# A change to a kernel

A Trainium2 kernel in raw Bass. Each change is traced through the code before it is run; then its result is given, and at the end why.

## The inputs

From the reference program:

~~~python
D_MODEL = 1024
BATCH = 1
SEQ = 1024
DEPTH = 1
CHUNK = 64
N_META = 16
HEAD_DIM = 64
SB_HEADS = 8
SWA_HEADS = 8
SWA_KV_HEADS = 2
SWA_GROUP = SWA_HEADS // SWA_KV_HEADS
SB_WIDTH = SB_HEADS * HEAD_DIM
SWA_WIDTH = SWA_HEADS * HEAD_DIM
SWA_KV_WIDTH = SWA_KV_HEADS * HEAD_DIM
MIX_WIDTH = SB_WIDTH + SWA_WIDTH
IN_WIDTH = 3 * SB_WIDTH + SWA_WIDTH + 2 * SWA_KV_WIDTH
IN_SPLITS = (SB_WIDTH, 2 * SB_WIDTH, 3 * SB_WIDTH, 3 * SB_WIDTH + SWA_WIDTH,
             3 * SB_WIDTH + SWA_WIDTH + SWA_KV_WIDTH)
SB_BLOCK = 128
WINDOW = 128
WINDOW_CHUNKS = WINDOW // CHUNK
ROPE_THETA = 10000.0
PEER_HEADS = 8
PEER_N_KEYS = 128
PEER_N_EXPERTS = PEER_N_KEYS * PEER_N_KEYS
PEER_KEY_DIM = 128
PEER_HALF = PEER_KEY_DIM // 2
PEER_TOPK = 16
PEER_TOKEN_BLOCK = 128
RMS_EPS = 1e-6
kernel_name = 'hybrid_stickbreak_swa_sink_peer_block'
_drawn_inputs = setup_inputs
def setup_inputs(seed: int = 0) -> dict:
    key = jax.random.key(seed)
    ks = jax.random.split(key, 16)
    f32 = jnp.float32
    nrm = lambda k, shape, s: jax.random.normal(k, shape, f32) * s
    return {
        'x': nrm(ks[0], (BATCH, SEQ, D_MODEL), 1.0),
        'meta_tokens': nrm(ks[1], (N_META, D_MODEL), 1.0),
        'ln_mix': 1.0 + nrm(ks[2], (DEPTH, D_MODEL), 0.02),
        'w_in': nrm(ks[3], (DEPTH, D_MODEL, IN_WIDTH), D_MODEL ** -0.5),
        'sb_out_norm': 1.0 + nrm(ks[4], (DEPTH, SB_WIDTH), 0.02),
        'swa_out_norm': 1.0 + nrm(ks[5], (DEPTH, SWA_WIDTH), 0.02),
        'sinks': nrm(ks[6], (DEPTH, SWA_HEADS), 0.5),
        'w_out': nrm(ks[7], (DEPTH, MIX_WIDTH, D_MODEL), MIX_WIDTH ** -0.5),
        'ln_ffn': 1.0 + nrm(ks[8], (DEPTH, D_MODEL), 0.02),
        'peer_query': nrm(ks[9], (DEPTH, D_MODEL, PEER_HEADS * PEER_KEY_DIM), D_MODEL ** -0.5),
        'peer_sub_keys': nrm(ks[10], (DEPTH, PEER_HEADS, 2, PEER_N_KEYS, PEER_HALF), PEER_HALF ** -0.5),
        'expert_u': nrm(ks[11], (DEPTH, PEER_N_EXPERTS, D_MODEL), D_MODEL ** -0.5),
        'expert_v': nrm(ks[12], (DEPTH, PEER_N_EXPERTS, D_MODEL), 0.1),
        'final_norm': 1.0 + nrm(ks[13], (D_MODEL,), 0.02),
    }
def setup_inputs(seed=0):
    import zlib
    import numpy as np
    out = dict(_drawn_inputs(seed))
    spreads = {}
    factors = {'sb_out_norm': 17.387,
     'swa_out_norm': 16.875,
     'sinks': 8.0,
     'ln_ffn': 30.244,
     'final_norm': 7.559}
    for name, (base, spread) in spreads.items():
        noise = np.random.default_rng([zlib.crc32(name.encode()), seed]).standard_normal(out[name].shape)
        drawn = base * np.exp(spread * noise) if base else spread * noise
        out[name] = __import__('jax').numpy.asarray(drawn.astype(out[name].dtype))
    for name, factor in factors.items():
        out[name] = (out[name] * factor).astype(out[name].dtype)
    return out
~~~

## The kernel

This version passes the check below. Parts that the changes do not touch are left out, as marked.

~~~python
from contextlib import ExitStack
import numpy as np
import concourse.bass as bass
from concourse import mybir
F32 = mybir.dt.float32
U32 = mybir.dt.uint32
ALU = mybir.AluOpType
ACT = mybir.ActivationFunctionType
AX = mybir.AxisListType
P = 128
D = 1024
SEQ = 1024
# ... lines 13 to 16 left out
DC = D // P
NT = SEQ // P
# ... lines 19 to 27 left out
NKEYS = 128
NEXP = NKEYS * NKEYS
TOPK = 16
PH = 8
K = PH * TOPK
NEG = -1e30
NB = 9
GRP = 2
NG = K // GRP
# ... lines 37 to 63 left out
LOGS, SOFT, LATER = 2, 4, 4
# ... lines 65 to 87 left out
QA, KA, QB, VA, KV = range(5)
# ... lines 89 to 92 left out
NF = len(FRONT_KINDS)
# ... lines 94 to 96 left out
NH = NF + 3
# ... lines 98 to 109 left out
STREAM_GROUPS = ([0, 1, 2, 4, 6, 7, 8, 9, 12, 20, 22, 24, 33, 36, 39]
                 + [NG * b + n for b in (1, 2) for n in (0, 1, 4, 5, 8, 9, 17, 18, 21, 22, 25, 26, 33, 35, 43, 45, 51, 53)])
STREAM_AT = {n: NH + k for k, n in enumerate(STREAM_GROUPS)}
STREAM_BLOCKS = 3
# ... lines 114 to 118 left out
PARTS = [((0, 1), (1, 2), (2, 4), (4, 6), (6, 8))] + [((0, 4), (4, 8))] * (NT - 1)
def part_number(t, i):
    return sum(len(parts) for parts in PARTS[:t]) + i + 1
ONE_MORE, NARROW, WIDE = 43, 56, STREAM_BLOCKS * NG
RING = [8, 7, 0, 4, 5, 6, 2, 3]
SLOT, BEFORE, _free = [], [], list(RING)
for _G in range(NT * K):
# ... lines 126 to 132 left out
    _free.append(SLOT[-1])
# ... lines 134 to 139 stand in the diff
C_GAIN = C_WM + 2 * WIN
C_LNM = C_GAIN + 8
C_ID64 = C_LNM + DC
C_LNF = C_ID64 + HALF
C_FN = C_LNF + DC
C_ALL = C_FN + DC
class Own:
    def __init__(self, engine, semaphore):
        self.engine, self.semaphore, self.n = engine, semaphore, 0
    def link(self, instruction):
        self.n += 1
        instruction.then_inc(self.semaphore, 1)
        self.engine.wait_ge(self.semaphore, self.n)
    def settle(self):
        if self.n:
# ... lines 155 to 161 stand in the diff
        def sem(name):
            return ctx.enter_context(nc.semaphore(name))
        def scratch(name, shape):
            return nc.dram_tensor(name, shape, F32, kind="Internal").ap()
        def parts(region, sizes):
            at, views = 0, []
            for words in sizes:
                views.append(region[:, at:at + words])
                at += words
            return views
        def grid(view, a):
            return view.rearrange("p (a n) -> p a n", a=a)
        ps = ctx.enter_context(nc.psum_tensor("ps", [P, 8, 512], F32))
        cst = sb("cst", C_ALL)
        ident = cst[:, C_ID:C_ID + P]
# ... lines 177 to 184 left out
        lnmix = cst[:, C_LNM:C_LNM + DC]
# ... lines 186 to 192 stand in the diff
        xt_of[0], xt_of[1] = parts(r_uv, [D, D])
# ... lines 194 to 201 left out
        r_wo = sb("r_wo", DC * D)
        wout = grid(r_wo[:, :], DC)
# ... lines 204 to 210 stand in the diff
        wchunk = ([grid(r_wo[:, D * u:D * u + D], DC) for u in range(DC)]
# ... lines 212 to 229 left out
        half = TOPK // 2 * NC
# ... lines 231 to 249 left out
        gates, gn3 = (g0, g1), grid(gn, PH)
        idxf3 = grid(idxf, PH)
        idx = (idx0.bitcast(U32), idx1.bitcast(U32))
# ... lines 253 to 264 left out
        q_first, (k_first_v,) = grid(hnn, PAIRS), parts(r_wk[:, TOP_AT:], [PAIRS * (GW + META)])
# ... lines 266 to 271 stand in the diff
            return sum(CHUNK_HOME[a] == CHUNK_HOME[c] for a in range(c + 1))
# ... lines 273 to 276 left out
        mx, nmx, se, rs, rden = (small[:, 4 + 8 * i:12 + 8 * i] for i in range(5))
        r2 = small[:, 44:46]
        r3 = small[:, 46:48]
        r4 = small[:, 48:50]
# ... lines 281 to 289 left out
        lq_dram = scratch("lq_dram", [P, PAIRS, SEQ])
# ... lines 291 to 296 stand in the diff
        x_in = [sem(f"x_in{i}") for i in range(NT + 1)]
        squared, scaled, turned, xT_ready = sem("squared"), sem("scaled"), sem("turned"), sem("xT_ready")
        v_summed, v_kept, zeroed = sem("v_summed"), sem("v_kept"), sem("zeroed")
        side_out, v_out, kf_out = sem("side_out"), sem("v_out"), sem("kf_out")
        chunk_in = [sem(f"chunk_in{i}") for i in range(NF + 2)]
# ... lines 302 to 321 left out
        mix_done, h2_ready, h2_squared, hn_ready = (
            sem("mix_done"), sem("h2_ready"), sem("h2_squared"), sem("hn_ready"))
        hnT_done, hnT_kept, qT_done, qT_kept, key_done, key_kept = (
            sem("hnT_done"), sem("hnT_kept"), sem("qT_done"), sem("qT_kept"), sem("key_done"),
            sem("key_kept"))
        gate_in, gate_exp, routed = sem("gate_in"), sem("gate_exp"), sem("routed")
        rows_in = [sem(f"rows_in{i}") for i in range(NB)]
# ... lines 329 to 341 stand in the diff
            eng.sem_inc(passed[name], 1)
# ... lines 343 to 345 left out
        def _(sp_eng):
# ... lines 347 to 409 left out
            for s in range(NS + 1):
# ... lines 411 to 423 left out
                if s == 13:
# ... lines 425 to 433 left out
                    for c in range(DC):
                        e.dma_start(wq[:, c, :], w_query[:, c, :]).then_inc(wq_in, 16)
                if s == 21:
                    gate(e, "sp", mix_done, 4)
                    stored(NF)
# ... lines 439 to 444 stand in the diff
                        i = STREAM_AT[n]
# ... lines 446 to 452 left out
            def late_moves(b, first):
# ... lines 454 to 468 left out
                for n, (u, last) in enumerate(LATE_LOADS[first]):
# ... lines 470 to 473 left out
                    if n == 2:
                        if pairs == 2:
                            if b < STREAM_BLOCKS:
# ... lines 477 to 482 stand in the diff
                        e.dma_start(grid(lkv[m], 2), lkv_dram[:, pair_of(i), j // 2, :, :].rearrange("p o k c -> p (o k) c")
# ... lines 484 to 497 left out
                if b < STREAM_BLOCKS:
# ... lines 499 to 512 stand in the diff
                if b < NT - 1:
# ... lines 514 to 517 left out
                    late_moves(b, LATE_OF[b])
# ... lines 519 to 528 stand in the diff
            g = nc.gpsimd
# ... lines 530 to 558 left out
            def gathers_of(b, late=None):
                for k in range(K):
# ... lines 561 to 570 left out
                    elif G < K:
                        if SLOT[G] == 2:
# ... lines 573 to 581 stand in the diff
                                late_add(b, late, u)
# ... lines 583 to 585 left out
        def _(act):
# ... lines 587 to 589 left out
            def log_exp_table():
                act.sem_inc(passed["act"], 1)
                a.preload_act_table_set("natural_log_exp_and_others")
            def rsqrt_of(r, sums, n):
                link(a.activation(r, sums, ACT.Ln, scale=1.0 / n, bias=epscol[0:r.shape[0], :]))
                return a.activation(r, r, ACT.Exp, scale=-0.5)
# ... lines 596 to 783 left out
                  26: ("keys", 0), 28: ("qT", 1), 30: ("keys", 1), 50: ("gexp", 0)}
# ... lines 785 to 795 stand in the diff
            def experts_of(b, more, late=None):
                for n in range(NG):
                    act.wait_ge(dotted, K * b + GRP * (n + 1))
                    link(a.activation(actv[:, GRP * n:GRP * n + GRP], actv[:, GRP * n:GRP * n + GRP], ACT.Gelu))
                    act.wait_ge(gid_ready, NG * b + n + 1)
                    for k in range(GRP * n, GRP * n + GRP):
                        a.activation(uv[:, SLOT[K * b + k], 0:HALF], gid[(NG * b + n) % 3][:, k % GRP, :], ACT.Copy,
# ... lines 803 to 814 stand in the diff
                            late_weights(b, late, u)
# ... lines 816 to 822 left out
        def _(dve):
# ... lines 824 to 830 left out
            def polish(r, sums, n):
                rows, w = r.shape
                m, q = (newton[0:rows, w * i:w * i + w] for i in range(2))
                v.tensor_scalar(m, sums, 1.0 / n, EPS, ALU.mult, ALU.add)
                link(v.tensor_tensor(q, r, r, ALU.mult))
                link(v.tensor_tensor(q, q, m, ALU.mult))
                link(v.tensor_scalar(q, q, -0.5, 1.5, ALU.mult, ALU.add))
                link(v.tensor_tensor(r, r, q, ALU.mult))
# ... lines 839 to 901 left out
            def spread(into, of, n0, n1):
                for q in range(GRP):
                    for j in range(GRP):
                        last = v.tensor_copy(
                            into[HALF * q:HALF * q + HALF, n0:n1].rearrange("p (m j) -> p m j", j=GRP)[:, :, j],
                            of[HALF * j:HALF * j + HALF, n0:n1].rearrange("p (m q) -> p m q", q=GRP)[:, :, q])
                return last
# ... lines 909 to 955 left out
            def tile_step(step, t):
# ... lines 957 to 980 left out
                elif step == "norm":
                    dve.wait_ge(exp_ready, t + 1)
                    link(v.tensor_tensor(rden, rs, se, ALU.add))
                    link(v.reciprocal(rden, rden))
# ... lines 985 to 990 stand in the diff
# ... lines 991 to 1014 left out
                elif step == "h2":
# ... lines 1016 to 1020 left out
                    v.scalar_tensor_tensor(out=hg, in0=ps[:, 4:6, :], scalar=r2[:, 1:2], in1=hg,
                                           op0=ALU.mult, op1=ALU.add).then_inc(h2_ready, 1)
# ... lines 1023 to 1029 stand in the diff
                                               in1=ps[:, 4 + part.start:4 + part.stop, :], op0=ALU.mult, op1=ALU.mult
# ... lines 1031 to 1049 left out
                elif step[0] == "routed":
                    h0, h1 = PARTS[t][step[1]]
                    heads = slice(h0, h1)
                    dve.wait_ge(gate_exp, part_number(t, step[1]))
                    link(v.tensor_reduce(gsum[:, heads], gn3[:, heads, :], AX.X, ALU.add))
# ... lines 1055 to 1061 stand in the diff
                    top16(topv, topi, s_all, (step[1], PH + step[1]))
# ... lines 1063 to 1080 left out
                elif step[0] == "best":
# ... lines 1082 to 1087 stand in the diff
                    tile_step(("look", step[1]), t)
# ... lines 1089 to 1109 left out
            for s in range(max(at0) + 1):
# ... lines 1111 to 1118 left out
                if s in at0:
# ... lines 1120 to 1126 left out
                    else:
# ... lines 1128 to 1145 stand in the diff
                    if n == TOPK // GRP * h0:
                        dve.wait_ge(routed, part_number(b, i))
# ... lines 1148 to 1152 left out
            def experts_of(b, more, late=None):
# ... lines 1154 to 1159 left out
                for n in range(NG + 1):
                    if n < NG:
# ... lines 1162 to 1176 stand in the diff
                        v.tensor_copy(h2cur[:, :], hs).then_inc(h2_copied, 1)
# ... lines 1178 to 1193 left out
        def _(pe):
# ... lines 1195 to 1361 left out
            def late_weigh(b, first, u):
# ... lines 1363 to 1367 left out
                gate(pe, "pe", lw_ready, unit_base(b, first) + u + 1)
# ... lines 1369 to 1377 stand in the diff
                if step == "gain":
# ... lines 1379 to 1381 left out
                elif step == "turn":
# ... lines 1383 to 1395 left out
                    t_.matmul(ps[:, 6, :], perm, qb_v, start=True, stop=True).then_inc(turn_done, 1)
                elif step == "scores":
# ... lines 1398 to 1404 stand in the diff
                            rows = slice(HD * h, HD * h + HD)
# ... lines 1406 to 1546 left out
            def experts_of(b, more, late=None):
                for n in range(NG):
# ... lines 1549 to 1556 left out
                    for i in range(2):
                        for j in range(GRP):
                            slot = SLOT[K * b + GRP * n + j]
                            last = t_.matmul(ps[HALF * j:HALF * j + HALF, i, :], uv[:, slot, 0:HALF],
# ... lines 1561 to 1576 stand in the diff
                    if late is not None:
                        for u in late_units(late, n - LATER):
                            late_later(b, late, u)
                        for u in late_units(late, n - WEIGHTS[late] - 1):
# ... lines 1581 to 1586 stand in the diff
    f = np.float32
# ... lines 1588 to 1597 left out
    part = np.concatenate([[0] * META, [1] * CHUNK, [2] * CHUNK, [3] * CHUNK])[None, :]
# ... lines 1599 to 1605 left out
    half = HD // 2
# ... lines 1607 to 1611 left out
def kernel(x, meta_tokens, ln_mix, w_in, sb_out_norm, swa_out_norm, sinks, w_out, ln_ffn, peer_query,
# ... lines 1613 to 1617 left out
    w_in, w_out = np.asarray(w_in)[0], np.asarray(w_out)[0]
# ... lines 1619 to 1622 left out
    w_chunks = np.stack([rows(m[:, P * i:P * i + P]) for m in (qa, ka, qb, va) for i in range(PAIRS)] + [rows(kb), rows(vb)])
    w_out = np.concatenate([w_out[:width], w_out[width:][order]])
    gains = np.concatenate([np.asarray(sb_out_norm)[0], np.asarray(swa_out_norm)[0][order]])
    consts = constants()
# ... lines 1627 to 1630 left out
    keys_t = np.asarray(peer_sub_keys)[0].transpose(1, 3, 0, 2).reshape(P, PH, NKEYS)
    given = [
        ("x", np.asarray(x)[0]), ("meta", np.asarray(meta_tokens)), ("w_chunks", w_chunks),
        ("w_v", rows(np.concatenate([m[:, w * i:w * i + w] for i in range(PAIRS) for m, w in ((va, P), (vb, FAR))], axis=1))), ("consts", consts),
# ... lines 1635 to 1640 stand in the diff
    for name, array in given:
        arrays["in_" + name] = np.ascontiguousarray(array)
        args.append(nc.dram_tensor("in_" + name, array.shape, F32, kind="ExternalInput").ap())
# ... lines 1644 to 1647 left out
~~~

## The check

Each version is built for the chip and then run in the instruction-level simulator with its race detector on. The run must end, and the outputs must be finite and agree with the reference within bounds. A version can fail by a data race, a semaphore race, a deadlock, NaN or inf, wrong values, a read of memory that it has not written, or a refusal by the build. The simulator fills memory that was never written with NaN and refuses most reads of bytes that still belong to an earlier tile.

## Change 1, to the kernel above

~~~diff
--- before.py
+++ after.py
@@ -134,6 +134,45 @@
     BEFORE.append(max((at for at in range(max(0, _G - NB), _G) if SLOT[at] == SLOT[_G]), default=None))
 VISIT = [SLOT[:G + 1].count(slot) for G, slot in enumerate(SLOT)]
 TILES = [0, 1, NT] + list(range(2, NT))
+NA = 16
+CUT = (NKEYS - NA) * NKEYS
+DENSE = (4, 5, 6)
+ND = len(DENSE)
+DT = ND * P
+DB = 4
+UNIT = 8
+NU_OF = P // UNIT
+CHUNK_U = 512 // (NA * UNIT)
+DOT_BANKS = (4, 5)
+ACT_BANKS, DVE_BANKS = (6, 3), (7, 2)
+STEP = 4
+SHARE = 16
+DOTS_AT = 30
+TABLE_SPLIT_AT, TABLE_TURN_AT, TABLE_KEEP_AT = (56, 58, 60), 62, 63
+ACT_STEPS_AT = {h: h for h in range(P // STEP)}
+DVE_UNITS_AT = {u: u for u in range(2 * NU_OF)}
+ACT_COUNTS_AT = {h + 1: h for h in range(P // STEP)}
+ACT_SHARES_AT = {4 * j: j for j in range(P // SHARE)}
+DVE_COUNTS_AT = {u + 1: u for u in range(2 * NU_OF)}
+COUNTED = CHUNK_U * UNIT
+ACT_TIMES_AT = {COUNTED // STEP * (m + 1) + 1: m for m in range(P // COUNTED)}
+DVE_TIMES_AT = {CHUNK_U * m + CHUNK_U + 1: m for m in range(2 * NU_OF // CHUNK_U)}
+SUMS_AT = [35 + 13 * v // 16 for v in range(2 * NA)]
+CLOSE_ADD_AT, CLOSE_SQUARE_AT, CLOSE_SCALE_AT = 61, 62, 63
+def dense_of(t):
+    return DENSE.index(t)
+def finished_before(t):
+    return sum(x not in DENSE for x in range(t))
+GAINS = []
+for _b in range(NT):
+    if _b and _b - 1 not in DENSE:
+        GAINS.append(("out", _b - 1))
+    GAINS.append(("ffn", _b + 1 if _b else 0))
+    if _b == 0:
+        GAINS.append(("ffn", 1))
+GAINS = GAINS[:-1] + [("out", NT - 1)]
+def gain_number(kind, t):
+    return GAINS.index((kind, t)) + 1
 C_ID, C_TRI, C_ONES, C_M01, C_MNEG, C_PERM = (P * i for i in range(6))
 C_IOTA = 6 * P
 C_WM = C_IOTA + NC
@@ -155,7 +194,7 @@
             self.engine.wait_ge(self.semaphore, self.n)
             self.engine.sem_clear(self.semaphore)
             self.n = 0
-def block_program(nc, x, meta, w_chunks, w_v, consts, rope_cs, w_out, sinks, w_query, keys_t, experts, out):
+def block_program(nc, x, meta, w_chunks, w_v, consts, rope_cs, w_out, sinks, w_query, keys_t, experts, dense_u, counts, out):
     with ExitStack() as ctx:
         def sb(name, words):
             return ctx.enter_context(nc.sbuf_tensor(name, [P, words], F32))
@@ -186,7 +225,8 @@
         ident64 = cst[:, C_ID64:C_ID64 + HALF]
         stage_v = sb("stage", D)
         oa_v = sb("oa", 2 * PAIRS * P)
-        keysT = grid(sb("keysT", PH * NKEYS), PH)
+        keysT_v = sb("keysT", PH * NKEYS)
+        keysT = grid(keysT_v, PH)
         r_uv = sb("r_uv", NB * 2 * D)
         uv = grid(r_uv[:, :], NB)
         xt_of = {}
@@ -204,7 +244,8 @@
         r_wq = sb("r_wq", DC * D)
         wq = grid(r_wq[:, :], DC)
         wv = r_wq[:, 0:DC * VW].rearrange("p (c i n) -> p c i n", c=DC, i=PAIRS)
-        stream_chunk = grid(sb("stream_chunk", D)[:, :], DC)
+        stream_chunk_v = sb("stream_chunk", D)
+        stream_chunk = grid(stream_chunk_v[:, :], DC)
         hnrep_v = sb("hnrep", GRP * D)
         hnrep = grid(hnrep_v[:, :], GRP)
         h2cur = sb("h2cur", D)
@@ -266,6 +307,25 @@
         k_first = grid(k_first_v, PAIRS)
         stage = [stage_v[:, GW * u:GW * u + GW] for u in range(STB)]
         kb_first = r_wk[:, TOP_AT + 2 * 256 + 2 * PH * NC + 512 + 2 * K:TOP_AT + 2 * 256 + 2 * PH * NC + 512 + 4 * K]
+        late_act_v, turned_v, counts_v, numbers_v, table0_v = parts(
+            r_wo[:, :], [NA * DT, 3 * ND * P, P + NA, P, 3 * P])
+        late_act = grid(late_act_v, NA)
+        turned_of = [grid(turned_v[:, 3 * P * i:3 * P * i + 3 * P], 3) for i in range(ND)]
+        key_iota, block_iota = counts_v[:, 0:P], counts_v[:, P:P + NA]
+        numbers = numbers_v.bitcast(U32)
+        late_hnT_v, dense_v, table1_v, table2_v = parts(r_wq[:, :], [DC * DT, DB * D, 3 * P, 3 * P])
+        late_hnT = grid(late_hnT_v, DC)
+        dense = [dense_v[:, D * u:D * u + D] for u in range(DB)]
+        table_of = [grid(view, 3) for view in (table0_v, table1_v, table2_v)]
+        marks = [view.rearrange("p (k n) -> p k n", k=UNIT) for view in
+                 (stage_v[:, :], stream_chunk_v[:, :], oa_v[:, :], keysT_v[:, :])]
+        act_marks, dve_marks = marks[0:2], marks[2:4]
+        dve_shares = [in_v[:, UNIT * NA * u:UNIT * NA * u + UNIT * NA].rearrange("p (k n) -> p k n", k=UNIT) for u in range(2)]
+        act_shares = [in_v[:, 256 + SHARE * NA * u:256 + SHARE * NA * u + SHARE * NA].rearrange("p (k n) -> p k n", k=SHARE)
+                      for u in range(2)]
+        spent = (stage_v[:, :], stream_chunk_v[:, :])
+        gn_kept = tops_v
+        closing = [pT_v[:, 0:D], pT_v[:, D:2 * D], h2cur[:, :]]
         def chunk_home(c):
             return wchunk[CHUNK_HOME[c]]
         def chunk_loads(c):
@@ -291,6 +351,9 @@
         lkv_dram = scratch("lkv_dram", [P, PAIRS, NT // 2, 2, 2 * P])
         lkm_dram = scratch("lkm_dram", [P, PAIRS, META])
         lvm_dram = scratch("lvm_dram", [META, PAIRS, P])
+        hn_dram = scratch("hn_dram", [ND, P, D])
+        route_dram = scratch("route_dram", [ND, P, 2, P])
+        part_dram = scratch("part_dram", [ND - 1, P, D])
         consts_in, side_in, wv_in = sem("consts_in"), sem("side_in"), sem("wv_in")
         gain_spread = sem("gain_spread")
         xs_out, xs_in = sem("xs_out"), sem("xs_in")
@@ -329,13 +392,20 @@
         idx_ready, dotted, diag_ready, rows_used = (
             sem("idx_ready"), sem("dotted"), sem("diag_ready"), sem("rows_used"))
         hs_in = sem("hs_in")
+        routes_ready, routes_out, hn_out, part_out = sem("routes_ready"), sem("routes_out"), sem("hn_out"), sem("part_out")
+        late_in, table_in, part_in = sem("late_in"), sem("table_in"), sem("part_in")
+        dots_done, dots_kept, dense_used = sem("dots_done"), sem("dots_kept"), sem("dense_used")
+        tables_split, tables_turned, tables_kept = sem("tables_split"), sem("tables_turned"), sem("tables_kept")
+        act_marked, act_shared, dve_marked, act_counted, dve_counted, act_timed, dve_timed = (
+            sem("act_marked"), sem("act_shared"), sem("dve_marked"), sem("act_counted"), sem("dve_counted"), sem("act_timed"),
+            sem("dve_timed"))
+        close_added, close_squared, close_ready = sem("close_added"), sem("close_squared"), sem("close_ready")
         gid_ready = sem("gid_ready")
         h2_copied, h2_free, h3_ready, h3_squared, out_ready, out_done = (
             sem("h2_copied"), sem("h2_free"), sem("h3_ready"), sem("h3_squared"), sem("out_ready"),
             sem("out_done"))
-        passed = {}
-        for name in ("pe", "act", "dve", "pool", "sp"):
-            passed[name] = sem("passed_" + name)
+        passed_one = sem("passed")
+        passed = {name: passed_one for name in ("pe", "act", "dve", "pool", "sp")}
         act_own, dve_own = sem("act_own"), sem("dve_own")
         def gate(eng, name, semaphore, value):
             eng.wait_ge(semaphore, value)
@@ -439,6 +509,27 @@
                     e.wait_ge(side_out, 16 * 2)
                     e.wait_ge(kb_out, 16)
                     load_window(1)
+            def store_columns(t):
+                e.wait_ge(hnT_kept, 2 * t + 2)
+                e.dma_start(hn_dram[dense_of(t)], sq_v).then_inc(hn_out, 16)
+            def store_routes(t):
+                i = dense_of(t)
+                e.wait_ge(routes_ready, i + 1)
+                e.dma_start(route_dram[i, :, 0, :], idxf).then_inc(routes_out, 16)
+                e.dma_start(route_dram[i, :, 1, :], gn).then_inc(routes_out, 16)
+            def load_routes(i):
+                e.dma_start(table_of[i][:, 0:2, :], route_dram[i]).then_inc(table_in, 16)
+            def load_dense(n):
+                if n >= DB:
+                    if n - DB < NA:
+                        e.wait_ge(dots_done, n - DB + 1)
+                    else:
+                        e.wait_ge(dense_used, n - DB - NA + 1)
+                a = n % NA
+                if n < NA:
+                    e.dma_start(dense[n % DB].rearrange("p (c k) -> p c k", c=DC), dense_u[a]).then_inc(chunk_in[n % DB], 16)
+                else:
+                    e.dma_start(dense[n % DB], experts[CUT + P * a:CUT + P * a + P, D:2 * D]).then_inc(chunk_in[n % DB], 16)
             def piece_moves(n0, n1):
                 for n in STREAM_GROUPS:
                     if n0 <= n < n1:
@@ -477,6 +568,10 @@
                                 stored(pieces_by(at))
                             load_queries(1)
                         gate(e, "sp", qT_done, PH * b + 2 * PH)
+                        if b in DENSE:
+                            store_routes(b)
+                        if b + 1 in DENSE:
+                            store_columns(b + 1)
                     if n >= LKB:
                         gate(e, "sp", lw_used, ub + LATE_LOADS[first][n - LKB][1] + 1)
                     if j < NT:
@@ -499,14 +594,21 @@
                     stored(pieces_by(NG * b + NG - 1))
                 load_window(b + 2)
             def store_block(b):
-                e.wait_ge(out_ready, b + 1)
-                e.dma_start(out[P * b:P * b + P, :], h2cur[:, :]).then_inc(out_done, 16)
+                if b in DENSE:
+                    e.wait_ge(h3_ready, b + 2)
+                    e.dma_start(part_dram[dense_of(b)], h2cur[:, :]).then_inc(part_out, 16)
+                    e.wait_ge(part_out, 16 * dense_of(b) + 16)
+                else:
+                    e.wait_ge(out_ready, b + 1)
+                    e.dma_start(out[P * b:P * b + P, :], h2cur[:, :]).then_inc(out_done, 16)
+                    e.wait_ge(out_done, 16 * b + 16)
             for b in range(NT):
+                if b == NT - 1:
+                    break
                 if b:
                     piece_moves(NG * b, NG * b + 2)
                     store_block(b - 1)
                     piece_moves(NG * b + 2, NG * b + 6)
-                    e.wait_ge(out_done, 16 * b)
                     e.sem_inc(h2_free, 1)
                 else:
                     piece_moves(0, 12)
@@ -519,10 +621,38 @@
                 elif b + 2 < NT:
                     gate(e, "sp", mix_done, 4 * b + 8)
                     load_window(b + 2)
+                    store_routes(b)
+                    store_columns(b + 1)
+            e.wait_ge(mix_done, 4 * NT)
+            e.dma_start(counts_v, counts).then_inc(late_in, 16)
+            e.wait_ge(routes_out, 32 * (ND - 1))
+            load_routes(0)
+            e.wait_ge(qT_done, PH * NT)
+            e.wait_ge(hn_out, 16 * ND)
+            for i in range(ND):
+                e.dma_start(late_hnT[:, :, P * i:P * i + P], hn_dram[i].rearrange("p (c n) -> p c n", c=DC)
+                            ).then_inc(late_in, 16)
+            for n in range(DB):
+                load_dense(n)
+            store_routes(NT - 2)
+            load_routes(1)
+            e.wait_ge(routes_out, 32 * ND)
+            load_routes(2)
+            for n in range(DB, NA + DB):
+                load_dense(n)
+            e.wait_ge(idx_ready, part_number(NT - 1, 1))
+            e.wait_ge(part_out, 16 * (ND - 1))
+            for i in range(ND - 1):
+                e.dma_start(closing[i], part_dram[i]).then_inc(part_in, 16)
+            for n in range(NA + DB, 2 * NA):
+                load_dense(n)
+            for i, t in enumerate(DENSE):
+                e.wait_ge(close_ready, i + 1)
+                e.dma_start(out[P * t:P * t + P, :], closing[i]).then_inc(out_done, 16)
             for h in range(2):
-                e.wait_ge(out_ready, NT + h)
+                e.wait_ge(out_ready, finished_before(NT - 1) + 1 + h)
                 cols = slice(D // 2 * h, D // 2 * h + D // 2)
-                e.dma_start(out[P * (NT - 1):P * NT, cols], h2cur[:, cols]).then_inc(out_done, 16)
+                e.dma_start(out[P * (NT - 1):P * NT, cols], hs[:, cols]).then_inc(out_done, 16)
             e.wait_ge(out_done, 16 * NT + 16)
         @block.gpsimd
         def _(pool):
@@ -573,9 +703,15 @@
                             gate(pool, "pool", xs_out, 16)
                     elif SLOT[G] in (2, 3):
                         gate(pool, "pool", proj_summed, NP)
-                    g.indirect_dma_start(uv[:, SLOT[G], :], None, experts,
-                                         bass.IndirectOffsetOnAxis(idx[b % 2][:, k:k + 1], 0)
-                                         ).then_inc(rows_in[SLOT[G]], 16)
+                    if b in DENSE:
+                        g.indirect_dma_start(uv[:, SLOT[G], :], None, experts,
+                                             bass.IndirectOffsetOnAxis(idx[b % 2][:, k:k + 1], 0),
+                                             bounds_check=CUT - 1, oob_is_err=False
+                                             ).then_inc(rows_in[SLOT[G]], 16)
+                    else:
+                        g.indirect_dma_start(uv[:, SLOT[G], :], None, experts,
+                                             bass.IndirectOffsetOnAxis(idx[b % 2][:, k:k + 1], 0)
+                                             ).then_inc(rows_in[SLOT[G]], 16)
                     if late is not None and k % GRP == GRP - 1:
                         for u in range(len(LATE[late][1])):
                             if add_group(b, late, u) == k // GRP:
@@ -785,11 +921,36 @@
             at_first = {6: "exp", 12: "pT", 14: "ob", 15: "oa", 17: "r2", 20: "h2sq", 23: "hnT", 26: ("qT", 0),
                         28: ("keys", 0), 29: ("qT", 1), 30: ("keys", 1), 50: ("gexp", 0)}
             own_first, own_at = {5: ("gexp", 1), 13: ("gexp", 2), 21: ("gexp", 3), 31: ("gexp", 4)}, {23: ("gexp", 1)}
+            def keep_dots(i):
+                act.wait_ge(dots_done, i + 1)
+                a.activation(late_act[:, i, :], ps[:, DOT_BANKS[i % 2], 0:DT], ACT.Gelu).then_inc(dots_kept, 1)
+            def keep_tables():
+                for i in range(ND):
+                    act.wait_ge(tables_turned, i + 1)
+                    a.activation(turned_of[i], grid(ps[:, (6, 7, 3)[i], 0:3 * P], 3), ACT.Copy).then_inc(tables_kept, 1)
+            def mark_step(h):
+                at = STEP * h
+                mark = act_marks[h // 2 % 2][:, STEP * (h % 2):STEP * (h % 2) + STEP, :]
+                if h == 0:
+                    act.wait_ge(late_in, 16 + 16 * ND)
+                if h >= 4:
+                    act.wait_ge(act_counted, h - 3)
+                for k in range(STEP):
+                    last = a.activation(mark[:, k, :], key_iota, ACT.Square, scale=-1.0, bias=turned_of[0][:, 1, at + k:at + k + 1])
+                link(last)
+                a.activation(mark, mark, ACT.Relu, scale=-2.0, bias=1.0).then_inc(act_marked, 1)
+            def close_square():
+                log_exp_table()
+                for i in range(ND):
+                    act.wait_ge(close_added, i + 1)
+                    link(a.activation(qT_v[:, :], closing[i], ACT.Square, accum_out=rs[:, 2 * i:2 * i + 1]))
+                    rsqrt_of(rs[:, 2 * i + 1:2 * i + 2], rs[:, 2 * i:2 * i + 1], D).then_inc(close_squared, 1)
             def finish(b):
                 if b == NT - 1:
                     log_exp_table()
                 act.wait_ge(h3_ready, b + 2)
-                link(a.activation(qT_v[:, :], h2cur[:, :], ACT.Square, accum_out=r4[:, 0:1]))
+                rows = hs if b == NT - 1 else h2cur[:, :]
+                link(a.activation(qT_v[:, :], rows, ACT.Square, accum_out=r4[:, 0:1]))
                 if b < NT - 1:
                     log_exp_table()
                 rsqrt_of(r4[:, 1:2], r4[:, 0:1], D).then_inc(h3_squared, 1)
@@ -803,12 +964,20 @@
                                      scale=actv[:, k:k + 1]).then_inc(diag_ready, 1)
                     if NG * b + n - 1 in STREAM_AT:
                         keep_piece(STREAM_AT[NG * b + n - 1])
-                    if n == 1 and b:
+                    if n == 1 and b and b - 1 not in DENSE:
                         finish(b - 1)
                     if more and n in (at if b else at_first):
                         tile_step((at if b else at_first)[n], b + 1)
                     if n in (own_at if b else own_first):
                         tile_step((own_at if b else own_first)[n], b)
+                    if b == NT - 2 and DOTS_AT <= n - 1 and (n - 1 - DOTS_AT) % 2 and (n - 1 - DOTS_AT) // 2 < NA:
+                        keep_dots((n - 1 - DOTS_AT) // 2)
+                    if b == NT - 2 and n == TABLE_KEEP_AT:
+                        keep_tables()
+                    if b == NT - 1 and n in ACT_STEPS_AT:
+                        mark_step(ACT_STEPS_AT[n])
+                    if b == NT - 1 and n == CLOSE_SQUARE_AT:
+                        close_square()
                     if late is not None and (late_units(late, n - WEIGHTS[late]) or late_units(late, n - LOGS)):
                         log_exp_table()
                         for u in late_units(late, n - WEIGHTS[late]):
@@ -985,6 +1154,8 @@
                     v.tensor_tensor(ssb[:, :, :], ssb[:, :, :], rden.unsqueeze(2).to_broadcast([P, HEADS, WIN]),
                                     ALU.mult).then_inc(p_ready, 1)
                 elif step == "pT":
+                    if t - 1 in DENSE:
+                        dve.wait_ge(hn_out, 16 * dense_of(t - 1) + 16)
                     for i in range(2):
                         dve.wait_ge(pt_done, 4 * t + i + 3)
                         last = v.tensor_copy(pT_of(t)[1][:, 4 * i:4 * i + 4, :], grid(ps[:, 4 + i, :], 4))
@@ -1023,7 +1194,7 @@
                 elif step == "hn":
                     dve.wait_ge(h2_squared, t + 1)
                     polish(r3[:, 1:2], r3[:, 0:1], D)
-                    dve.wait_ge(gain_spread, max(1, 2 * t))
+                    dve.wait_ge(gain_spread, gain_number("ffn", t))
                     for i in range(2 if t == 0 else 1):
                         part = slice(i, i + 1) if t == 0 else slice(0, 2)
                         v.scalar_tensor_tensor(out=grid(hnn, 2)[:, part, :], in0=grid(hs, 2)[:, part, :], scalar=r3[:, 1:2],
@@ -1055,7 +1226,15 @@
                     link(v.reciprocal(gsum[:, heads], gsum[:, heads]))
                     link(v.tensor_tensor(gn3[:, heads, :], gn3[:, heads, :],
                                          gsum[:, heads].unsqueeze(2).to_broadcast([P, h1 - h0, TOPK]), ALU.mult))
-                    spread(gates[t % 2], gn, TOPK * h0, TOPK * h1).then_inc(routed, 1)
+                    if t in DENSE:
+                        cols = slice(TOPK * h0, TOPK * h1)
+                        if step[1] == 1:
+                            dve.sem_inc(routes_ready, 1)
+                        link(v.scalar_tensor_tensor(out=gn_kept[:, cols], in0=idxf[:, cols], scalar=float(CUT),
+                                                    in1=gn[:, cols], op0=ALU.is_lt, op1=ALU.mult))
+                        spread(gates[t % 2], gn_kept, TOPK * h0, TOPK * h1).then_inc(routed, 1)
+                    else:
+                        spread(gates[t % 2], gn, TOPK * h0, TOPK * h1).then_inc(routed, 1)
                 elif step[0] == "top":
                     if step[1] % 4 == 0 or (t, step[1]) == (0, 1):
                         gate(dve, "dve", key_kept, 4 * t + 2 + 2 * (step[1] // 4))
@@ -1082,6 +1261,8 @@
                     top16(tops, pos, cs, (step[1],))
                 elif step[0] == "look":
                     h = step[1]
+                    if h == 0 and t - 1 in DENSE:
+                        dve.wait_ge(routes_out, 32 * dense_of(t - 1) + 32)
                     look_up(h, 0, 2, eq_pT if (h < PH // 2 if t else h in (2, 3)) else eq_ssb)
                 elif step[0] == "pick":
                     tile_step(("best", step[1]), t)
@@ -1128,18 +1309,68 @@
                         tile_step(at0[s], 0)
             def add_rows(b):
                 dve.wait_ge(rows_used, K * b + K + NB)
-                hg = h2cur[:, :].rearrange("p (a n) -> p a n", a=2)
+                hg = grid(hs if b == NT - 1 else h2cur[:, :], 2)
                 v.tensor_tensor(hg, ps[:, 0:2, :], hg, ALU.add).then_inc(h3_ready, 1)
             def finish(b):
-                dve.wait_ge(h3_squared, b + 1)
+                dve.wait_ge(h3_squared, finished_before(b) + 1)
                 polish(r4[:, 1:2], r4[:, 0:1], D)
-                dve.wait_ge(gain_spread, 2 * b + (3 if b < NT - 1 else 2))
-                hg = grid(h2cur[:, :], 2)
+                dve.wait_ge(gain_spread, gain_number("out", b))
+                hg = grid(hs if b == NT - 1 else h2cur[:, :], 2)
+                g0 = 2 if b == NT - 1 else 4
                 for h in range(2 if b == NT - 1 else 1):
                     part = slice(h, h + 1) if b == NT - 1 else slice(0, 2)
                     v.scalar_tensor_tensor(out=hg[:, part, :], in0=hg[:, part, :], scalar=r4[:, 1:2],
-                                           in1=ps[:, 4 + part.start:4 + part.stop, :], op0=ALU.mult, op1=ALU.mult
+                                           in1=ps[:, g0 + part.start:g0 + part.stop, :], op0=ALU.mult, op1=ALU.mult
                                            ).then_inc(out_ready, 1)
+            def split_table(i):
+                rows, second = table_of[i][:, 0, :], table_of[i][:, 2, :]
+                dve.wait_ge(table_in, 16 * ND)
+                link(v.tensor_copy(numbers, rows))
+                link(v.tensor_scalar(numbers, numbers, NKEYS - 1, None, ALU.bitwise_and))
+                link(v.tensor_copy(second, numbers))
+                v.tensor_tensor(rows, rows, second, ALU.subtract).then_inc(tables_split, 1)
+            def mark_unit(u):
+                mark, share = dve_marks[u % 2], dve_shares[u % 2]
+                i, k0 = 1 + u // NU_OF, UNIT * (u % NU_OF)
+                if u == 0:
+                    dve.wait_ge(tables_kept, ND)
+                    dve.wait_ge(late_in, 16 + 16 * ND)
+                if u >= 2:
+                    dve.wait_ge(dve_counted, u - 1)
+                v.tensor_tensor(mark, key_iota.unsqueeze(1).to_broadcast([P, UNIT, P]),
+                                turned_of[i][:, 1, k0:k0 + UNIT].unsqueeze(2).to_broadcast([P, UNIT, P]), ALU.is_equal)
+                link(v.tensor_tensor(share, block_iota.unsqueeze(1).to_broadcast([P, UNIT, NA]),
+                                     turned_of[i][:, 0, k0:k0 + UNIT].unsqueeze(2).to_broadcast([P, UNIT, NA]), ALU.is_equal))
+                v.tensor_tensor(share, share, turned_of[i][:, 2, k0:k0 + UNIT].unsqueeze(2).to_broadcast([P, UNIT, NA]), ALU.mult
+                                ).then_inc(dve_marked, 1)
+            def share_gates(j):
+                share, k0 = act_shares[j % 2], SHARE * j
+                if j == 0:
+                    dve.wait_ge(tables_kept, 1)
+                    dve.wait_ge(late_in, 16 + 16 * ND)
+                if j >= 2:
+                    dve.wait_ge(act_counted, SHARE // STEP * (j - 1))
+                link(v.tensor_tensor(share, block_iota.unsqueeze(1).to_broadcast([P, SHARE, NA]),
+                                     turned_of[0][:, 0, k0:k0 + SHARE].unsqueeze(2).to_broadcast([P, SHARE, NA]), ALU.is_equal))
+                v.tensor_tensor(share, share, turned_of[0][:, 2, k0:k0 + SHARE].unsqueeze(2).to_broadcast([P, SHARE, NA]), ALU.mult
+                                ).then_inc(act_shared, 1)
+            def times_counts(m, at, bank, timed):
+                dve.wait_ge(dots_kept, NA)
+                v.tensor_tensor(late_act[:, :, at:at + COUNTED], late_act[:, :, at:at + COUNTED],
+                                ps[:, bank, 0:COUNTED * NA].rearrange("p (k a) -> p a k", a=NA), ALU.mult).then_inc(timed, 1)
+            def close_add(i):
+                dve.wait_ge(dense_used, NA)
+                if i < ND - 1:
+                    dve.wait_ge(part_in, 16 * (ND - 1))
+                hg = grid(closing[i], 2)
+                v.tensor_tensor(hg, ps[:, 2 + 2 * i:4 + 2 * i, :], hg, ALU.add).then_inc(close_added, 1)
+            def close_scale(i):
+                dve.wait_ge(close_squared, i + 1)
+                dve.wait_ge(gain_spread, gain_number("out", NT - 1))
+                polish(rs[:, 2 * i + 1:2 * i + 2], rs[:, 2 * i:2 * i + 1], D)
+                hg = grid(closing[i], 2)
+                v.scalar_tensor_tensor(out=hg, in0=hg, scalar=rs[:, 2 * i + 1:2 * i + 2], in1=ps[:, 2:4, :], op0=ALU.mult,
+                                       op1=ALU.mult).then_inc(close_ready, 1)
             def gated_ident(m):
                 b, n = m // NG, m % NG
                 for i, (h0, h1) in enumerate(PARTS[b]):
@@ -1162,15 +1393,39 @@
                         for k in range(GRP * n, GRP * n + GRP):
                             slot = SLOT[K * b + k]
                             dve.wait_ge(rows_in[slot], 16 * VISIT[K * b + k])
-                            v.tensor_tensor_reduce(uv[:, slot, 0:D], uv[:, slot, 0:D], hnrep[:, k % GRP, :], 1.0, 0.0,
+                            if b in DENSE and k >= 2:
+                                dve.wait_ge(dotted, K * b + k - 1)
+                            v.tensor_tensor_reduce(spent[k % 2] if b in DENSE else uv[:, slot, 0:D], uv[:, slot, 0:D],
+                                                   hnrep[:, k % GRP, :], 1.0, 0.0,
                                                    ALU.mult, ALU.add, actv[:, k:k + 1]).then_inc(dotted, 1)
                         if NG * b + n + 1 < NG * NT:
                             gated_ident(NG * b + n + 1)
                     if n == 0 and b:
                         add_rows(b - 1)
-                    if n == 3 and b:
+                    if n == 3 and b and b - 1 not in DENSE:
                         finish(b - 1)
-                    if n == (9 if later_gain else 7 if b else 12):
+                    if b == NT - 2 and n in TABLE_SPLIT_AT:
+                        split_table(TABLE_SPLIT_AT.index(n))
+                    if b == NT - 1:
+                        if n in DVE_UNITS_AT:
+                            mark_unit(DVE_UNITS_AT[n])
+                        if n in ACT_SHARES_AT:
+                            share_gates(ACT_SHARES_AT[n])
+                        if n in DVE_TIMES_AT:
+                            m = DVE_TIMES_AT[n]
+                            dve.wait_ge(dve_counted, CHUNK_U * m + CHUNK_U)
+                            times_counts(m, P + COUNTED * m, DVE_BANKS[m % 2], dve_timed)
+                        if n in ACT_TIMES_AT:
+                            m = ACT_TIMES_AT[n]
+                            dve.wait_ge(act_counted, COUNTED // STEP * (m + 1))
+                            times_counts(m, COUNTED * m, ACT_BANKS[m % 2], act_timed)
+                        if n == CLOSE_ADD_AT:
+                            for i in range(ND):
+                                close_add(i)
+                        if n == CLOSE_SCALE_AT:
+                            for i in range(ND):
+                                close_scale(i)
+                    if n == (9 if later_gain else 7 if b else 12) and b < NT - 1:
                         if b == 0:
                             dve.wait_ge(proj_summed, SPARE)
                         dve.wait_ge(h2_free, b + 1)
@@ -1369,9 +1624,66 @@
                 at = 2 * P + P * (j % 2)
                 unit_weigh(ps[:, 6, GW * (i % 2):GW * (i % 2) + GW], c0, r, lkv[load_with(first, u) % LKB][:, at:at + P], lw[u % 2],
                            j == 2 * g + 1, j == NT)
-            def spread_gain(at):
+            def dense_dots(h):
+                a_, half = h // 2, h % 2
+                if h == 0:
+                    pe.wait_ge(late_in, 16 + 16 * ND)
+                    pe.wait_ge(qT_kept, 2 * NT)
+                if half == 0:
+                    pe.wait_ge(chunk_in[a_ % DB], 16 * (a_ // DB + 2))
+                    if a_ >= 2:
+                        pe.wait_ge(dots_kept, a_ - 1)
+                w = dense[a_ % DB].rearrange("p (c k) -> p c k", c=DC)
+                for c in range(4 * half, 4 * half + 4):
+                    last = t_.matmul(ps[:, DOT_BANKS[a_ % 2], 0:DT], w[:, c, :], late_hnT[:, c, :], start=c == 0, stop=c == DC - 1)
+                if half:
+                    last.then_inc(dots_done, 1)
+            def turn_tables():
+                pe.wait_ge(key_kept, 4 * NT)
+                for i in range(ND):
+                    pe.wait_ge(tables_split, i + 1)
+                    for place, which in ((0, 0), (1, 2), (2, 1)):
+                        last = t_.transpose(ps[:, (6, 7, 3)[i], P * place:P * place + P], table_of[i][:, which, :], ident)
+                    last.then_inc(tables_turned, 1)
+            def count_tokens(bank, at, mark, share):
+                for k in range(mark.shape[1]):
+                    last = t_.matmul(ps[:, bank, NA * (at + k):NA * (at + k) + NA], mark[:, k, :], share[:, k, :],
+                                     start=True, stop=True)
+                return last
+            def count_dve(u):
+                m = u // CHUNK_U
+                if u == 0:
+                    pe.wait_ge(tables_kept, ND)
+                pe.wait_ge(dve_marked, u + 1)
+                if u % CHUNK_U == 0 and m >= 2:
+                    pe.wait_ge(dve_timed, m - 1)
+                count_tokens(DVE_BANKS[m % 2], UNIT * (u % CHUNK_U), dve_marks[u % 2], dve_shares[u % 2]).then_inc(dve_counted, 1)
+            def count_act(h):
+                m, each = h * STEP // COUNTED, SHARE // STEP
+                if h == 0:
+                    pe.wait_ge(tables_kept, ND)
+                pe.wait_ge(act_marked, h + 1)
+                pe.wait_ge(act_shared, h // each + 1)
+                if h * STEP % COUNTED == 0 and m >= 2:
+                    pe.wait_ge(act_timed, m - 1)
+                count_tokens(ACT_BANKS[m % 2], h * STEP % COUNTED, act_marks[h // 2 % 2][:, STEP * (h % 2):STEP * (h % 2) + STEP, :],
+                             act_shares[h // each % 2][:, STEP * (h % each):STEP * (h % each) + STEP, :]).then_inc(act_counted, 1)
+            def dense_sums(v_):
+                a_, i = v_ // 2, v_ % 2
+                n = NA + a_
+                if v_ == 0:
+                    pe.wait_ge(act_timed, P // COUNTED)
+                    pe.wait_ge(dve_timed, 2 * P // COUNTED)
+                if i == 0:
+                    pe.wait_ge(chunk_in[n % DB], 16 * (n // DB + 2))
+                for j in range(ND):
+                    last = t_.matmul(ps[:, 2 + 2 * j + i, :], late_act[:, a_, P * j:P * j + P],
+                                     dense[n % DB][:, 512 * i:512 * i + 512], start=a_ == 0, stop=a_ == NA - 1)
+                if i == 1:
+                    last.then_inc(dense_used, 1)
+            def spread_gain(at, first=4):
                 for c in range(DC):
-                    last = t_.matmul(ps[:, 4 + c // 4, P * (c % 4):P * (c % 4) + P], cst[:, at + c:at + c + 1].to_broadcast([P, P]),
+                    last = t_.matmul(ps[:, first + c // 4, P * (c % 4):P * (c % 4) + P], cst[:, at + c:at + c + 1].to_broadcast([P, P]),
                                      ident, start=True, stop=True)
                 last.then_inc(gain_spread, 1)
             def tile_step(step, t):
@@ -1398,7 +1710,7 @@
                     pe.wait_ge(rope_done, t + 1)
                     if t == 0:
                         pe.wait_ge(xT_ready, len(TILES))
-                    elif t > 1:
+                    elif t > 1 and t - 2 not in DENSE:
                         pe.wait_ge(out_ready, t - 1)
                     for c in range(4):
                         for h in range(2):
@@ -1561,16 +1873,13 @@
                                              uv[:, slot, D + 512 * i:D + 512 * i + 512], start=n == 0, stop=n == NG - 1)
                             if i == 1:
                                 last.then_inc(rows_used, 1)
-                    if b == NT - 1 and NG - 6 <= n < NG - 1:
-                        for i in range(2):
-                            t_.matmul(ps[:, 2 + i, :], ident, wout[:, i, 0:512], start=True, stop=True)
                     if NG * b + n in STREAM_AT and not (b and n == 0):
                         sum_piece(STREAM_AT[NG * b + n])
-                    if n == 2 and b:
+                    if n == 2 and b and b - 1 not in DENSE:
                         spread_gain(C_FN)
-                    if n == NG - 24 and not more:
-                        pe.wait_ge(out_ready, b)
-                        spread_gain(C_FN)
+                    if b == NT - 1 and n == CLOSE_ADD_AT:
+                        pe.wait_ge(close_added, 1)
+                        spread_gain(C_FN, 2)
                     if more:
                         for step in (at if b else at_first).get(n, ()):
                             tile_step(step, b + 1)
@@ -1581,6 +1890,18 @@
                             late_weigh(b, late, u)
                         for u in late_units(late, n):
                             late_scores(b, late, u, 1)
+                    if b == NT - 2 and DOTS_AT <= n < DOTS_AT + 2 * NA:
+                        dense_dots(n - DOTS_AT)
+                    if b == NT - 2 and n == TABLE_TURN_AT:
+                        turn_tables()
+                    if b == NT - 1:
+                        if n in ACT_COUNTS_AT:
+                            count_act(ACT_COUNTS_AT[n])
+                        if n in DVE_COUNTS_AT:
+                            count_dve(DVE_COUNTS_AT[n])
+                        for v_ in range(2 * NA):
+                            if SUMS_AT[v_] == n:
+                                dense_sums(v_)
             for b in range(NT):
                 experts_of(b, b < NT - 1, LATE_OF[b] if b < len(LATE_OF) else None)
 def constants():
@@ -1635,6 +1956,8 @@
         ("rope_cs", rope_table()), ("w_out", rows(w_out)), ("sinks", np.asarray(sinks)[0]),
         ("w_query", rows(np.asarray(peer_query)[0])), ("keys_t", keys_t),
         ("experts", np.concatenate([np.asarray(expert_u)[0], np.asarray(expert_v)[0]], axis=1)),
+        ("dense_u", np.asarray(expert_u)[0][CUT:].reshape(NA, P, DC, P).transpose(0, 3, 2, 1)),
+        ("counts", np.tile(np.concatenate([np.arange(NKEYS), CUT + NKEYS * np.arange(NA)]).astype(np.float32), (P, 1))),
     ]
     nc = bacc.Bacc("TRN2", target_bir_lowering=False, num_devices=1, dynamic_dma_scratch_size=4096)
     arrays, args = {}, []
~~~

### Trace

1. Diff in order.
- Constants: `CUT` = 14336, `DENSE` = (4,5,6), dot banks 4/5, count banks 6/3 and 7/2, schedules, and the `GAINS` list.
- Signature gains `dense_u, counts`. `keysT_v` and `stream_chunk_v` get names. New views lie over r_wo, r_wq, stage, stream_chunk, oa, keysT, in_v, tops_v, pT_v and h2cur.
- Three DRAM scratches, new semaphores, and one shared `passed` semaphore.
- SP: column/route stores, dense loads, a loop that breaks at b=7, new closing stores.
- Pool: bounded gathers for dense blocks.
- ACT: `keep_dots`, `keep_tables`, `mark_step`, `close_square`.
- DVE: waits in pT and look, filtered gates, `spent`, tables, counts, closing.
- PE: dots, table turns, counts, sums, gain into banks 2/3. The dummy matmuls are removed.
- Host: two new inputs.

2. Do the new views fit? r_wo: 16·384 + 9·128 + 144 + 128 + 384 = 6144+1152+144+128+384 = 7952 of 8192 words. r_wq: 3072+4096+384+384 = 7936 of 8192. stage, stream_chunk and keysT hold 1024 words = 8·128 each. No new SBUF buffer is added. They fit.

3. Is r_wo or r_wq overwritten early? SP waits `mix_done, 4 * NT` before `counts_v` and table 0. `late_act` is written only after `dots_done`, which PE raises after tile 7's mix. The r_wq loads follow `qT_done, PH * NT`. The removed dummy matmuls were the later `wout` readers printed. Closed.

4. Gain numbers: ffn0=1, ffn1=2, out0=3, ffn2=4, out1=5, ffn3=6, out2=7, ffn4=8, out3=9, ffn5=10, ffn6=11, ffn7=12, out7=13. PE spreads `C_FN` at n=2 only if b-1 is not dense, so blocks 5, 6 and 7 skip it, and once at b=7, n=61. The counts agree. `out_ready`: blocks 0–3 give 4, the last block 2; SP waits 5 and 6. `h3_squared` follows `finished_before`. `out_done`: 4+3+2 = 9 stores, 144 = 16·8+16.

5. h2cur across the dense blocks. `store_block(4)` and `store_block(5)` wait `h3_ready` b+2, store to `part_dram` and wait `part_out`, then `h2_free` rises. `h2_free` reaches 7 by b=6, and DVE skips its wait at b=7. Block 6's sum stays in h2cur as `closing[2]`; block 7 adds into `hs`, which no further tile rewrites. Consistent.

6. Bounded gather: what does DVE read for a skipped row? Slots have been visited many times before block 4, so stale bytes are finite. The dense output goes to `spent`, so a stale row is not multiplied in place again. `gn_kept` = (idxf < CUT)·gn is zero there, so the diag is zero and the stale value half adds 0. `spent[k % 2]` is guarded by `dotted, K * b + k - 1`, the completion of k-2. For k=0,1 the printed lines show no such wait; in blocks 5 and 6 both writers are DVE, and linked work in left-out lines stands between. No printed fault.

7. Stores of idxf and gn. `routes_ready` rises after the linked normalisation of part 1. DVE's look at h=0 waits `routes_out` 32, 64, 96 for tiles 5, 6, 7. Could this deadlock for tile 7? `store_routes(6)` follows only `qT_done` 64, `hn_out` 48 and four loads without waits. Tile 7's queries precede its look, and routes of tile 6 follow its own part in block 6. No cycle. `store_columns` runs for 4, 5, 6 (from b=3, 4, 5), and pT of tile t+1 waits `hn_out`. Whether look scratch `eq_pT` meets `sq_v` is in left-out lines.

8. Dots. PE n=30 loads late_hnT after `late_in` 64 (counts plus three). Half 1 of block i lands at n=31+2i; ACT keeps it at n=32+2i, the last at PE 61, ACT 62. Block 2 at n=34 waits `dots_kept` 1. Bank width is 384 of 512. `chunk_in` targets 32, 48, ... assume one earlier load per semaphore, as the chunk loads imply. Loads n=4..19 wait `dots_done` n-3; n=20..31 wait `dense_used` n-19. One load per buffer is in flight. `dense_u` transposed to [a, d, c, key] fits lhsT.

9. Tables: split at DVE 56, 58, 60 with `table_in` 48. The copy to U32, the AND with 127 and the copy back are linked, and the subtract follows. PE turns at 62 into banks 6, 7, 3 after `key_kept` 32; ACT keeps at 63. Order (0,0),(1,2),(2,1) gives base, key, gate, matching the readers. Does `mark_step(0)` read `turned_of[0]` without a wait? Block 7's n=0 Gelu is linked after `keep_tables`, and the Trainium skill states the ScalarE queue is strict FIFO. DVE and PE wait `tables_kept`. Closed.

10. Marks and counts in block 7. u=0: first `tables_kept` 3, so keysT (`key_kept`) and oa are free. u=5: waits `dve_counted` 4, given at PE n=4. u=31: counted 30 at PE n=30. ACT h=4 waits `act_counted` 1 (PE n=1); h=31 waits 28 (PE n=28). Shares j=2 wait `act_counted` 4; PE h=8 waits `act_shared` 3 (DVE n=8). Every wait looks to an earlier n, so no cycle. (idx−iota)² then Relu(1−2·x) gives 1 or 0. Block numbers CUT+128a match `block_iota`.

11. Times: DVE at n=5,9,…,33 waits `dve_counted` 4(m+1), PE n=4(m+1). ACT parts at 9,17,25,33 wait 8(m+1). Bank reuse m≥2 waits timed m-1, which is the reader of m-2. Each count matmul uses start=True on its own 16 columns. The Trainium skill says `first_mm` clears bits and not data, so packed results survive.

12. Sums at n=35..60 in banks 2..7, after `act_timed` 4 and `dve_timed` 8, which imply `dots_kept` 16. DVE n=61 waits `dense_used` 16 (PE 60). PE n=61 waits `close_added` 1 before overwriting banks 2/3, exactly the banks `close_add(0)` read. ACT 62 squares; DVE 63 waits `close_squared` and gain 13. `finish(7)` reads the same banks 2/3. The closing loads into pT wait `idx_ready` of tile 7 and `part_out` 32; block 7's SP waits do not depend on later SP work.

13. Shared `passed`: the printed lines only increment it. The whole semaphore total cannot be formed here, though five became one.

14. Weighing: no printed count, bank or buffer order fails. The riskiest new access is the overwrite of banks 2/3 by the final gain, closed by `pe.wait_ge(close_added, 1)`. Remaining risk lies in left-out aliases (`sq_v`, `in_v`, `eq_pT`) and the semaphore total. The forecast is that this version passes.

Verdict before the run: it passes the check (chance of passing: 73 in 100).

### Result

The version passed the check. It also gave the right result on a Trainium2 chip.

## Why change 1 passed

A near version failed with a data race:

~~~text
RaceCondition: Single-core race (core 0)
WRITE(stage) without proper synchronization with prior op WRITE(stage) which is DVE instruction #2745, but this WRITE is only synchronized with DVE instructions through #2744.
Prior Instruction I-14755 : DVE TENSOR_TENSOR_REDUCE wait:S[rows_in5]>=1072 out=[dt.float32@stage_set:[[1024, 128], [1, 1024]], dt.float32@r_wk_set+11680:[[12192, 128], [1, 1]]] in=[dt.float32@r_uv_set+10240:[[18432, 128], [1, 1024]], dt.float32@hnrep_set:[[2048, 128], [1, 1024]], 0, 1] isa_opcode=174 verify=True op_name=TENSOR_TENSOR_REDUCE rd1_en=True subdim=0 shape=CustomDveShape.TTSS imm2=0.0 row=1 perf_max=0 stateful=False 
[cut]
~~~

From that version to this one:

~~~diff
--- before.py
+++ after.py
@@ -324,6 +324,6 @@
         act_shares = [in_v[:, 256 + SHARE * NA * u:256 + SHARE * NA * u + SHARE * NA].rearrange("p (k n) -> p k n", k=SHARE)
                       for u in range(2)]
-        spent = stage_v[:, :]
-        gn_kept = stream_chunk_v[:, 0:K]
+        spent = (stage_v[:, :], stream_chunk_v[:, :])
+        gn_kept = tops_v
         closing = [pT_v[:, 0:D], pT_v[:, D:2 * D], h2cur[:, :]]
         def chunk_home(c):
@@ -1394,5 +1394,7 @@
                             slot = SLOT[K * b + k]
                             dve.wait_ge(rows_in[slot], 16 * VISIT[K * b + k])
-                            v.tensor_tensor_reduce(spent if b in DENSE else uv[:, slot, 0:D], uv[:, slot, 0:D],
+                            if b in DENSE and k >= 2:
+                                dve.wait_ge(dotted, K * b + k - 1)
+                            v.tensor_tensor_reduce(spent[k % 2] if b in DENSE else uv[:, slot, 0:D], uv[:, slot, 0:D],
                                                    hnrep[:, k % GRP, :], 1.0, 0.0,
                                                    ALU.mult, ALU.add, actv[:, k:k + 1]).then_inc(dotted, 1)
~~~

In blocks 4, 5 and 6 every `tensor_tensor_reduce` sends its unused product to `spent[k % 2]`, so `stage` is written for even k and `stream_chunk` for odd k. The product is never read. Only the accumulator column `actv[:, k:k + 1]` matters, yet two writes of the same bytes still need an order.

`dve.wait_ge(dotted, K * b + k - 1)` supplies it. Each reduce adds one to `dotted`, so at b=4, k=2 the wait is for 513, which is the completion of k=0, the last writer of `stage`. At k=127 it is for 638, the completion of k=125. The reduce between them, k-1, may still be running, but it writes the other buffer.

The near version had one `spent = stage_v[:, :]` and no such wait. Its message shows this: a write of `stage` lacks order with DVE instruction #2745, a `TENSOR_TENSOR_REDUCE` whose output is `stage_set`, and is ordered only through #2744. The message as cut does not name the later write, but among the lines that differ only the reduce writes `stage`, and ordering the reduces removed the race. The deciding rule follows: the race detector does not take issue order on DVE as an order between two writes.

Taking `stream_chunk` as the second buffer also moved `gn_kept` to `tops_v`, since it had lain there.

The trace in hindsight. The forecast was right. Step 6 decided it: it quotes the `dotted` guard and reads it as the completion of k-2. The last step instead ranked banks 2 and 3 as the riskiest access.

Step 7 is false: "follows only `qT_done` 64, `hn_out` 48 and four loads". SP also waits `mix_done` 32 and `routes_out` 64 before `store_routes(6)`, and `routes_ready` 3 inside it. Its finding of no cycle survives.

Step 6 for k=0 and 1, step 7 on `eq_pT`, step 8 on the earlier `chunk_in` load and step 13 on the semaphore total rest on left-out lines. The pass settles these for the simulator, and the chip run gave the right result. No step checked `gn_kept` against the other users of `tops_v`.

To carry over. When a DVE instruction's unwanted output is redirected to a shared scratch buffer, check that each write is ordered after the last write to that same buffer by a wait or an explicit drain, even on one engine and even if nobody reads it.
